# A change to a kernel

A Trainium2 kernel in raw Bass. Each change is traced through the code before it is run; then its result is given, and at the end why.

## The inputs

From the reference program:

~~~python
D_MODEL = 1024
BATCH = 1
SEQ = 2048
DEPTH = 2
EPS = 1e-6
GLA_HEADS = 4
GLA_DK = 64
GLA_DV = 128
GLA_GATE_RANK = 16
GLA_TAU = 16.0
GLA_CHUNK = 64
GLA_WIDTH = GLA_HEADS * GLA_DV
MLA_HEADS = 4
MLA_Q_RANK = 256
MLA_KV_RANK = 128
MLA_NOPE = 128
MLA_ROPE = 64
MLA_V = 128
MLA_QBLOCK = 128
MLA_WIDTH = MLA_HEADS * MLA_V
ROPE_THETA = 10000.0
SG_GROUPS = 8
SG_WIDTH = 2 * D_MODEL
SG_CHUNK = 128
N_EVEN = (DEPTH + 1) // 2
N_ODD = DEPTH // 2
EVEN_SPLITS = (GLA_HEADS * GLA_DK, GLA_HEADS * GLA_DK, GLA_WIDTH, GLA_GATE_RANK, GLA_GATE_RANK, GLA_WIDTH,
               MLA_Q_RANK, MLA_KV_RANK, MLA_ROPE, MLA_WIDTH)
EVEN_IN = sum(EVEN_SPLITS)
ODD_IN = 3 * SG_WIDTH
kernel_name = "hybrid_gla_mla_gmlp_encoder"
_drawn_inputs = setup_inputs
def setup_inputs(seed: int = 0) -> dict:
    key = jax.random.key(seed)
    ks = jax.random.split(key, 32)
    nrm = lambda k, shape, s: jax.random.normal(k, shape, jnp.float32) * s
    gain = lambda k, shape: 1.0 + nrm(k, shape, 0.02)
    D = D_MODEL
    x = nrm(ks[0], (BATCH, SEQ, D), 1.0)
    c = nrm(ks[1], (BATCH, D), 1.0)
    positions = jnp.arange(SEQ, dtype=jnp.int32)[None, :] + jax.random.randint(ks[2], (BATCH, 1), 0, 1024, jnp.int32)
    return {
        "x": x,
        "c": c,
        "positions": positions,
        "w_mod": nrm(ks[3], (DEPTH, D, 3 * D), 0.5 * D ** -0.5),
        "b_mod": nrm(ks[4], (DEPTH, 3 * D), 0.1),
        "g_pre": gain(ks[5], (DEPTH, D)),
        "g_post": gain(ks[6], (DEPTH, D)),
        "w_in_e": nrm(ks[7], (N_EVEN, D, EVEN_IN), D ** -0.5),
        "gla_w_gate_f": nrm(ks[8], (N_EVEN, GLA_GATE_RANK, GLA_HEADS * GLA_DK), GLA_GATE_RANK ** -0.5),
        "gla_b_gate_f": nrm(ks[9], (N_EVEN, GLA_HEADS * GLA_DK), 0.5),
        "gla_w_gate_b": nrm(ks[10], (N_EVEN, GLA_GATE_RANK, GLA_HEADS * GLA_DK), GLA_GATE_RANK ** -0.5),
        "gla_b_gate_b": nrm(ks[11], (N_EVEN, GLA_HEADS * GLA_DK), 0.5),
        "gla_g_norm": gain(ks[12], (N_EVEN, GLA_DV)),
        "mla_g_q": gain(ks[13], (N_EVEN, MLA_Q_RANK)),
        "mla_w_uq": nrm(ks[14], (N_EVEN, MLA_Q_RANK, MLA_HEADS * (MLA_NOPE + MLA_ROPE)), MLA_Q_RANK ** -0.5),
        "mla_g_kv": gain(ks[15], (N_EVEN, MLA_KV_RANK)),
        "mla_w_ukv": nrm(ks[16], (N_EVEN, MLA_KV_RANK, MLA_HEADS * (MLA_NOPE + MLA_V)), MLA_KV_RANK ** -0.5),
        "w_out_e": nrm(ks[17], (N_EVEN, GLA_WIDTH + MLA_WIDTH, D), (GLA_WIDTH + MLA_WIDTH) ** -0.5),
        "w_in_o": nrm(ks[18], (N_ODD, D, ODD_IN), D ** -0.5),
        "sg_g_norm": gain(ks[19], (N_ODD, SG_WIDTH)),
        "sg_b_norm": nrm(ks[20], (N_ODD, SG_WIDTH), 0.02),
        "sg_w_s": nrm(ks[21], (N_ODD, SG_GROUPS, SG_CHUNK, SG_CHUNK), SG_CHUNK ** -0.5),
        "sg_b_s": 1.0 + nrm(ks[22], (N_ODD, SG_GROUPS, SG_CHUNK), 0.1),
        "w_out_o": nrm(ks[23], (N_ODD, SG_WIDTH, D), SG_WIDTH ** -0.5),
    }
def setup_inputs(seed=0):
    import zlib
    import numpy as np
    out = dict(_drawn_inputs(seed))
    spreads = {}
    factors = {'g_pre': 3.381,
     'g_post': 6.079,
     'gla_g_norm': 8.0,
     'mla_g_q': 8.0,
     'mla_g_kv': 8.0,
     'sg_g_norm': 8.0,
     'sg_b_norm': 8.0,
     'sg_b_s': 2.708}
    for name, (base, spread) in spreads.items():
        noise = np.random.default_rng([zlib.crc32(name.encode()), seed]).standard_normal(out[name].shape)
        drawn = base * np.exp(spread * noise) if base else spread * noise
        out[name] = __import__('jax').numpy.asarray(drawn.astype(out[name].dtype))
    for name, factor in factors.items():
        out[name] = (out[name] * factor).astype(out[name].dtype)
    return out
~~~

## The kernel

This version passes the check below. Parts that the changes do not touch are left out, as marked.

~~~python
from contextlib import ExitStack
import numpy as np
import concourse.bass as bass
from concourse import mybir
F32 = mybir.dt.float32
F32R = mybir.dt.float32r
I32 = mybir.dt.int32
ALU = mybir.AluOpType
ACT = mybir.ActivationFunctionType
AX = mybir.AxisListType.X
ds = bass.ds
P = 128
D = 1024
S = 2048
KD = D // P
NT = S // P
NB = S // 512
EPS = 1e-6
TAU = 16.0
# ... lines 20 to 35 left out
C_SLOT = {**{T_GK + n: C_KQ + n for n in range(4)}, **{T_GV + n: C_V + n for n in range(4)},
# ... lines 37 to 42 left out
def emit(nc, a, out):
# ... lines 44 to 56 left out
    with ExitStack() as ctx:
        def sem(name):
            return ctx.enter_context(nc.semaphore(name))
        def at(name, off, shape, dt=F32):
            return nc.alloc_sbuf_tensor_at(name, shape, dt, offset=off)
        K = 1024
# ... lines 63 to 116 left out
        def gate_rows(sp):
            for l in range(2):
                sp.dma_start(gate[:, l, :], a["gpost"][l:l + 1, :].broadcast_to([P, D])).then_inc(s_gp, 16)
# ... lines 120 to 158 left out
        def norm_load(sp, l, groups):
            src = a["x"] if l == 0 else x1
            for g in groups:
# ... lines 162 to 169 left out
                dst = xt[:, g % 2, :, :] if l == 0 else (xt4 if g == 4 else xt5)[:, :, :]
                sp.dma_start(dst, src[q * 512:(q + 1) * 512, :].rearrange("(t p) d -> p t d", p=P)
# ... lines 172 to 184 left out
        def h_block(m):
            return (m % 8, slice((m // 8 % 4) * 512, (m // 8 % 4 + 1) * 512))
# ... lines 187 to 190 left out
        def norm_act(act, m):
# ... lines 192 to 194 left out
            if k % 2 == 0:
# ... lines 196 to 198 left out
                act.activation(nt(l)[:, m % 4, :], PS[:, h_bank(m), :], ACT.Identity, bias=mod_b[:, l, k:k + 1],
                               scale=mod_a[:, l, k:k + 1]).then_inc(s_h32[0], 1)
                act.activation(hTh[:, k, b], PS[:, h_bank(m), :], ACT.Identity, bias=mod_b[:, l, k:k + 1],
                               scale=mod_a[:, l, k:k + 1]).then_inc(s_hh, 1)
# ... lines 203 to 205 left out
        def norm_pool_front(pool, g):
            for p in range(2):
                c = slice(32 + 4 * (g % 2) + 2 * p, 34 + 4 * (g % 2) + 2 * p)
                r = slice(40 + 4 * (g % 2) + 2 * p, 42 + 4 * (g % 2) + 2 * p)
# ... lines 210 to 258 left out
        def tile_split(pool, g, h, s, w):
# ... lines 260 to 263 left out
            pool.tensor_tensor(hi, w[0][:, s, :], zero[:, 0:1].broadcast_to([P, D]), ALU.add).then_inc(s_whi, 1)
            pool.wait_ge(s_whi, g + 1)
            pool.tensor_tensor(lo, w[0][:, s, :], hi.bitcast(F32), ALU.subtract).then_inc(s_wlo, 1)
        def tile_block(pe, s, tb, bank, w, normed=None):
            b = slice(tb * 512, (tb + 1) * 512)
# ... lines 269 to 283 left out
        def proj_store(sp, j):
            g, tb = BLOCKS[j]
            sp.wait_ge(s_pev, j + 1)
            if g in C_SLOT:
                dst = chnk[4 * tb:4 * tb + 4, :, C_SLOT[g], :].rearrange("t p c -> p t c")
                sp.dma_start(dst, pev[:, j % 2, :].rearrange("p (t c) -> p t c", t=4)).then_inc(s_pst[j % 2], 16)
# ... lines 290 to 398 left out
        NG = 8
        UNITS = [(n, 2 * half + u) for n in (2, 3, 0, 1) for half in range(2) for u in range(2)]
        def gates_load(sp):
            sp.wait_ge(s_tp, 32)
            sp.wait_ge(s_hl, 32)
            for dst, src in ((gw2[:, :], a["w2"]), (gb2[:, :], a["b2"]), (ggn[:, :], a["gnorm"]),
                             (gmask[:, :], a["cst"][:, C_MASK:C_INVF])):
                sp.dma_start(dst, src).then_inc(s_gc, 16)
# ... lines 407 to 424 left out
        def gates_act(act, i):
# ... lines 426 to 428 left out
            for u in range(2):
                act.wait_ge(s_gl, 2 * i + u + 1)
                act.activation(gt1[:, u, :], PS[:, 2 + 2 * (i % 2) + u, :], ACT.Abs, bias=gb2[:, n:n + 1]).then_inc(s_ga, 1)
            act.wait_ge(s_ga, 6 * i + 2)
            act.activation(gt1[:, :, :], gt1[:, :, :], ACT.Exp, scale=-1.0).then_inc(s_ga, 2)
            act.wait_ge(s_ga, 6 * i + 4)
            act.activation(gt1[:, :, :], gt1[:, :, :], ACT.Ln, bias=1.0).then_inc(s_ga, 2)
# ... lines 436 to 494 left out
        s_las = [sem("s_las0"), sem("s_las1")]
# ... lines 496 to 513 left out
        def level_store(sp, y):
# ... lines 515 to 517 left out
            sp.dma_start(gla_a[t, :, 2 * p:2 * p + 2, :], l_att[:, p, :, :]).then_inc(s_las[p], 16)
        def level_distances(dve, y):
# ... lines 520 to 525 left out
            for l, w in enumerate(LEVELS):
# ... lines 527 to 533 left out
                dve.tensor_tensor(x[:, :, :, 0, :], mid0.unsqueeze(3).broadcast_to([P, 2, n, w]), fe[:, :, :, 0, :], ALU.subtract
                                  ).then_inc(s_mf, 1)
                dve.tensor_tensor(x[:, :, :, 1, :], ef[:, :, :, 1, :], mid1.unsqueeze(3).broadcast_to([P, 2, n, w]), ALU.subtract
                                  ).then_inc(s_mf, 1)
        def level_exp(act, y):
            act.wait_ge(s_mf, 2 * NLV * (y + 1))
            x = xa[:, y % 2].rearrange("p d l c -> p (d l c)")
            act.activation(x, x, ACT.Exp, scale=1.0 / TAU).then_inc(s_mx, 1)
        def level_products(dve, y):
# ... lines 543 to 545 left out
            dve.tensor_tensor(xa[:, p], xa[:, p], l_kq[:, t % 2 * 2 + p].unsqueeze(2).broadcast_to([P, 2, NLV, P]), ALU.mult
                              ).then_inc(s_mq, 1)
        def level_pe(pe, y):
# ... lines 549 to 554 left out
            for l in range(NLV + 1):
                o = (l - 1) % (NLV + 1) * HB
                for b in range(2):
                    mine = slice(HB * b, HB * b + HB)
                    its = slice(HB * (1 - b), HB * (2 - b)) if l == 0 else mine
                    for h in range(2):
                        r = slice(DK * h, DK * h + DK)
# ... lines 562 to 565 left out
        def level_sums(dve, y):
# ... lines 567 to 571 left out
            dve.tensor_tensor(x, PS[:, 2 + 2 * p:4 + 2 * p, 0:NLV * HB], gmask[:, :].unsqueeze(1).broadcast_to([P, 2, NLV * HB]),
# ... lines 573 to 579 left out
            if t:
                dve.wait_ge(s_las[p], 16 * t)
            for b in range(2):
                mine = slice(HB * b, HB * b + HB)
                dve.tensor_tensor(l_att[mine, p, :, mine], x[mine, :, 0:HB], x[mine, :, 2 * HB:3 * HB], ALU.add).then_inc(s_ma, 1)
        def level_across(act, y):
            t, p = y // 2, y % 2
            act.wait_ge(s_mm, y + 1)
            if t:
                act.wait_ge(s_las[p], 16 * t)
            for b in range(2):
                mine = slice(HB * b, HB * b + HB)
# ... lines 592 to 631 left out
        def back_factors(act, n):
            act.wait_ge(s_bl[1], 16 * (n + 1))
            act.activation(et[:, :, :], et[:, :, :], ACT.Exp, scale=1.0 / TAU).then_inc(s_bx, 1)
# ... lines 635 to 672 left out
        def back_contribution(pe, n):
# ... lines 674 to 677 left out
            for h in range(GH):
                r = slice(DK * (h % 2), DK * (h % 2) + DK)
# ... lines 680 to 683 left out
        def proj_sp(sp):
# ... lines 685 to 692 left out
            proj_load(sp, 6)
            proj_store(sp, 8 + NG)
            gates_store(sp, NG - 1)
            for tp in ((0, 0), (0, 1)):
                level_fe(sp, *tp)
            level_kq(sp, 0, 0)
            level_fe(sp, 1, 0)
            for y in range(NU):
                j, n = 17 + 2 * y, y - Y_BACK
                if y and y % 2 == 0 and j // 4 + 2 < N_TILES:
                    proj_load(sp, j // 4 + 2)
                if 0 <= n < NT - 1:
                    back_store_s(sp, n)
# ... lines 706 to 712 stand in the diff
                        main_fk(sp, t)
                proj_store(sp, j)
                if y == NU - 1:
                    level_store(sp, y - 3)
                    for t in range(2):
                        main_att(sp, t)
                    main_vs(sp, 1)
                if n == -1:
                    back_load(sp, 0)
                    back_decay(sp, 0)
                if y == 0:
                    for tp in ((0, 1), (1, 0)):
                        level_kq(sp, *tp)
# ... lines 726 to 745 left out
        def proj_act(act):
# ... lines 747 to 752 left out
            for y in range(NU):
# ... lines 754 to 764 left out
                if y == NU - 1:
# ... lines 766 to 768 left out
                    main_turned(act, 0)
# ... lines 770 to 784 left out
                if y:
                    level_products(dve, y - 1)
                if n >= 0:
                    back_turned(dve, n)
                if y >= 2:
                    level_sums(dve, y - 2)
                if n == -2:
                    back_start(dve)
                if n >= -1 and n + 1 < NT:
                    back_weighted(dve, n + 1)
            level_products(dve, NU - 1)
        def proj_pool(pool):
# ... lines 797 to 803 stand in the diff
        def proj_pe(pe):
            for i in range(NG):
                proj_block(pe, 8 + i)
                if i:
                    gates_pe(pe, i - 1)
            proj_block(pe, 8 + NG)
            gates_pe(pe, NG - 1)
            for y in range(NU):
                j, n = 17 + 2 * y, y - Y_BACK
                proj_block(pe, j)
                if n >= 0:
                    back_turn(pe, n)
# ... lines 816 to 821 left out
        M0 = H0
# ... lines 823 to 844 left out
        krl = at("krl", M0 + 103 * K, [P, S], F32R)
        kr32 = at("kr32", M0 + 103 * K, [P, S])
        wqh = at("wqh", M0 + 111 * K, [P, 2, D], F32R)
        wql = at("wql", M0 + 119 * K, [P, 2, D], F32R)
        cq32 = at("cq32", M0 + 127 * K, [P, 2, S])
        cql = at("cql", M0 + 127 * K, [P, 2, S], F32R)
        cqh = at("cqh", M0 + 143 * K, [P, 2, S], F32R)
        wq = at("wq", M0 + 79 * K, [P, 2, 512])
        wqn = at("wqn", M0 + 83 * K, [P, MH, QR])
        wkn = at("wkn", M0 + 190 * K, [P, MH, KVR])
        nst = at("nst", M0 + 159 * K, [P, 2, 512])
        rst = at("rst", M0 + 163 * K, [P, 2, 512])
# ... lines 857 to 866 stand in the diff
        mturn0 = at("mturn0", M0 + 149 * K, [P, 512])
        wv = at("wv", M0 + 188 * K, [P, MH * MV])
        wvh = at("wvh", M0 + 192 * K, [P, MH * MV], F32R)
        wvl = at("wvl", M0 + 194 * K, [P, MH * MV], F32R)
        mcol = at("mcol", X0 + 69 * K + 576, [P, 8])
# ... lines 872 to 877 stand in the diff
        s_krl, E_krl = s_gst, 32 * NG
        s_krd, E_krd = s_gcum, 4 * NG
        s_pw = sem("s_pw")
        s_pkv, E_pkv = s_gmin, 4 * NG
        s_pwh = sem("s_pwh")
        s_pwl, E_pwl = s_ga, 6 * NG
        s_psq = sem("s_psq")
        s_pss = sem("s_pss")
        s_pr = sem("s_pr")
        s_prb = sem("s_prb")
        s_pn = sem("s_pn")
        s_ph = sem("s_ph")
# ... lines 890 to 893 left out
        s_qd = sem("s_qd")
# ... lines 895 to 908 left out
        s_mrb = sem("s_mrb")
        s_mor = sem("s_mor")
        s_mgz = sem("s_mgz")
        s_mst = [sem("s_mst0"), sem("s_mst1")]
        s_mzl, E_mzl = s_ll, 16 * NT
        s_mla, E_mla = s_lk, 16 * NT // 2
        s_wqr, E_wqr = s_bl[0], 32 * NT
        s_fold, E_fold = s_bl[1], 16 * NT
        def blk(tb):
            return slice(tb * 512, (tb + 1) * 512)
        Q_COL = {1: 0, 3: 1, 4: 4, 5: 6, 6: 2, 7: 5, 8: 7, 9: 3}
        Q_ORD = {n: o for o, n in enumerate(Q_COL)}
# ... lines 921 to 927 stand in the diff
            return 3 + (10 * tb + n + 1) % 3
        def lat_read(pe, g):
            tb, n = divmod(g, 10)
            if n == 0:
                pe.wait_ge(s_pr, 2 * tb + 2)
            elif n == 2:
                pe.wait_ge(s_pn, tb + 1)
            elif n in NOPE_USE:
                pe.wait_ge(s_qa, 4 * tb + NOPE_USE.index(n) + 1)
            else:
                pe.wait_ge(s_qd, 6 * tb + {4: 1, 5: 2, 7: 4, 8: 5}[n])
        def lat_load(sp, tb):
            if tb >= 2:
# ... lines 941 to 950 stand in the diff
            sp.dma_start(mcol[:, 5:6], a["gkv"]).then_inc(s_rot, 16)
        def lat_weights(sp):
            sp.dma_start(wqn[:, :, :], a["wqn"]).then_inc(s_pw, 16)
            sp.dma_start(wkn[:, :, :], a["wkn"]).then_inc(s_pw, 16)
            sp.dma_start(wq[:, :, :], a["wq"]).then_inc(s_wqr, 16)
        def rope_keys(sp, tb):
            if tb:
                sp.wait_ge(s_krl, E_krl + 80 * tb)
            for dst, to, src, n in ((kr32, 0, 0, 64), (kr32, 64, 0, 64), (krs, 0, 32, 32), (krs, 32, 0, 64), (krs, 96, 0, 32)):
                sp.dma_start(dst[to:to + n, blk(tb)], projT[T_GA, O_RKR + src:O_RKR + src + n, blk(tb)]).then_inc(s_krl, 16)
        def nope_store(act, tb, n):
            m = 4 * tb + n
            act.wait_ge(s_qa, m + 1)
            act.dma_start(q_all[:, n * S + tb * 512:n * S + (tb + 1) * 512], nst[:, n % 2, :]).then_inc(s_qn[n % 2], 16)
        def rope_store(sp, tb, r):
            sp.wait_ge(s_qd, 6 * tb + 3 * r + 3)
            for h in range(2):
# ... lines 968 to 975 stand in the diff
                lat_load(sp, 2 + t // 4)
            for r in range(2):
                if t >= 4 + r and (t - r) % 4 == 0:
                    rope_store(sp, (t - r) // 4 - 1, r)
        def fold_pe(pe):
            pe.wait_ge(s_pw, 32)
            pe.wait_ge(s_mm, NU)
            pe.wait_ge(s_mb, NU)
            for k in range(2):
                for h in range(MH):
                    mm = pe.matmul(PS[:, 3 + 2 * k, h * KVR:(h + 1) * KVR], wqn[:, h, k * P:(k + 1) * P], wkn[:, h, :],
                                   start=True, stop=True)
                mm.then_inc(s_fold, 1)
        def lat_weights_act(act):
            act.wait_ge(s_rot, 48)
            act.wait_ge(s_wqr, E_wqr + 16)
            for k in range(2):
                act.activation(wqh[:, k, 512:], wq[:, k, :], ACT.Identity, bias=zero[:, 0:1], scale=mcol[:, 3 + k:4 + k]).then_inc(s_pwh, 1)
            main_turned(act, 1)
            for k in range(2):
                act.wait_ge(s_fold, E_fold + k + 1)
                act.activation(wqh[:, k, 0:512], PS[:, 3 + 2 * k, :], ACT.Identity, bias=zero[:, 0:1], scale=mcol[:, 3 + k:4 + k]
                               ).then_inc(s_pwh, 1)
        def lat_weights_dve(dve):
            dve.wait_ge(s_rot, 48)
            for k in range(2):
                dve.wait_ge(s_pwh, k + 1)
                dve.scalar_tensor_tensor(wql[:, k, 512:], wq[:, k, :], mcol[:, 3 + k:4 + k], wqh[:, k, 512:].bitcast(F32),
                                         ALU.mult, ALU.subtract).then_inc(s_pwl, 1)
            for k in range(2):
                dve.wait_ge(s_pwh, k + 3)
                dve.scalar_tensor_tensor(wql[:, k, 0:512], PS[:, 3 + 2 * k, :], mcol[:, 3 + k:4 + k], wqh[:, k, 0:512].bitcast(F32),
                                         ALU.mult, ALU.subtract).then_inc(s_pwl, 1)
        def lat_act(act, t):
            tb, ph = t // 4, t % 4
            if ph == 0 and 1 <= tb:
                act.wait_ge(s_krd, E_krd + 4 * (tb - 1) + 3)
                act.activation(krh[:, blk(tb - 1)], kr32[:, blk(tb - 1)], ACT.Copy).then_inc(s_ph, 1)
            if t == 0:
                lat_weights_act(act)
            if ph == 0 and tb < NB:
                act.wait_ge(s_pl[tb % 2], 32 * (tb // 2 + 1))
                if tb:
                    act.wait_ge(s_pss, tb)
# ... lines 1020 to 1035 stand in the diff
            if t == 5:
                act.wait_ge(s_pkv, E_pkv + 16)
                act.activation(wvh[:, :], wv[:, :], ACT.Copy).then_inc(s_pwh, 1)
        def lat_evict(act, t):
            if 2 <= t:
                m = t - 2
                tb, n = m // 4, NOPE_USE[m % 4]
                act.wait_ge(s_qp, 8 * tb + Q_ORD[n] + 1)
                if m >= 2:
                    act.wait_ge(s_qn[m % 2], 16 * (m // 2))
                act.activation(nst[:, m % 2, :], PS[:, l_bank(tb, n), :], ACT.Copy).then_inc(s_qa, 1)
        def lat_dve(dve, t):
            tb, ph = t // 4, t % 4
            if t == 0:
                lat_weights_dve(dve)
            if ph == 0 and 1 <= tb:
                b = blk(tb - 1)
                dve.wait_ge(s_ph, 3 * tb)
                dve.tensor_tensor(krl[:, b], kr32[:, b], krh[:, b].bitcast(F32), ALU.subtract).then_inc(s_krd, 1)
            if ph == 0 and tb < NB:
                b = blk(tb)
                dve.wait_ge(s_ph, 3 * tb + 1)
                dve.wait_ge(s_psq, 2 * tb + 2)
                dve.tensor_tensor(cql[:, :, b], cq32[:, :, b], cqh[:, :, b].bitcast(F32), ALU.subtract).then_inc(s_plo, 1)
            if ph == 1 and tb < NB:
                r = slice(4 * tb, 4 * tb + 4)
                dve.wait_ge(s_pss, tb + 1)
                dve.tensor_scalar(rq2[:, 0, r], PS[:, l_bank(tb, 0), 0:4], 1.0 / QR / SM_SCALE ** 2, EPS / SM_SCALE ** 2, ALU.mult,
                                  ALU.add).then_inc(s_pr, 1)
                dve.tensor_scalar(rq2[:, 1, r], PS[:, l_bank(tb, 0), 4:8], 1.0 / KVR, EPS, ALU.mult, ALU.add).then_inc(s_pr, 1)
            if ph == 2 and tb < NB:
                dve.wait_ge(s_prb, tb + 1)
                dve.scalar_tensor_tensor(ck32[:, blk(tb)], ck32[:, blk(tb)], mcol[:, 5:6], PS[:, l_bank(tb, 2), :], ALU.mult, ALU.mult
                                         ).then_inc(s_pn, 1)
# ... lines 1070 to 1076 stand in the diff
                dve.tensor_tensor(kr32[:, b], kr32[:, b], krs[:, b], ALU.add).then_inc(s_krd, 1)
                dve.wait_ge(s_ph, 3 * tb + 2)
                dve.tensor_tensor(ckl[:, b], ck32[:, b], ckh[:, b].bitcast(F32), ALU.subtract).then_inc(s_plo, 1)
            if t == 6:
                dve.wait_ge(s_pwh, 5)
                dve.tensor_tensor(wvl[:, :], wv[:, :], wvh[:, :].bitcast(F32), ALU.subtract).then_inc(s_pwl, 1)
            if 1 <= t <= NT:
                tb, ph = lat_phase(t)
                r = ph - 3
                if r >= 0:
                    n = SWAP_USE[r]
                    dve.wait_ge(s_qp, 8 * tb + Q_ORD[n] + 1)
                    if r:
                        dve.wait_ge(s_qd, 6 * tb + 3)
                    elif tb:
                        dve.wait_ge(s_qd, 6 * tb)
                    dve.tensor_tensor(rsw[:, r, :], PS[:, l_bank(tb, n), :], sinb[:, tb % 2, :], ALU.mult).then_inc(s_qd, 1)
                    dve.wait_ge(s_qd, 6 * tb + 3 * r + 2)
                    dve.tensor_tensor(rst[:, r, :], rst[:, r, :], rsw[:, r, :], ALU.add).then_inc(s_qd, 1)
                if 0 <= r + 1 < 2:
                    r, n = r + 1, ROT_USE[r + 1]
# ... lines 1098 to 1121 stand in the diff
            elif k == 2:
                pool.tensor_scalar(turn[:, :], ang, float(1 / (2 * np.pi)), magic, ALU.mult, ALU.add).then_inc(s_ang, 1)
            elif k == 3:
                pool.tensor_scalar(turn[:, :], turn[:, :], -magic, None, ALU.add).then_inc(s_ang, 1)
            elif k == N_ANG - 1:
                pool.tensor_scalar(ang, ang, lim, -lim, ALU.min, ALU.max).then_inc(s_ang, 1)
            elif k % 2 == 0:
                pool.tensor_scalar(mturned[:, :], turn[:, :], -(c1, c2, c3)[k // 2 - 2], None, ALU.mult).then_inc(s_ang, 1)
# ... lines 1130 to 1140 stand in the diff
                pool.wait_ge(s_pr, 2 * tb + 2)
                pool.tensor_tensor(r, r, negh[:, 0:8].rearrange("p (a b) -> p a b", a=2), ALU.pow).then_inc(s_pk, 1)
        def lat_pe(pe, t, part):
            if not 1 <= t <= NT:
                return
            tb, ph = lat_phase(t)
            for n in LAT_USES[ph][part]:
                bank = PS[:, l_bank(tb, n), :]
                if 10 * tb + n >= 3:
                    lat_read(pe, 10 * tb + n - 3)
                if n == 0:
                    pe.wait_ge(s_psq, 2 * tb + 2)
                    for u in range(4):
                        tok = slice(u * P, (u + 1) * P)
# ... lines 1155 to 1158 left out
                elif n == 2:
                    pe.wait_ge(s_pk, tb + 1)
                    for u in range(4):
                        mm = pe.matmul(bank[:, u * P:(u + 1) * P], rq2[:, 1, 4 * tb + u:4 * tb + u + 1].broadcast_to([P, P]),
                                       ident[:, :], start=True, stop=True)
                    mm.then_inc(s_prb, 1)
                else:
# ... lines 1166 to 1169 left out
                    c = slice(Q_COL[n] * P, (Q_COL[n] + 1) * P)
                    for k in range(2):
                        pe.matmul(bank, wqh[:, k, c], cqh[:, k, blk(tb)], start=(k == 0), stop=False)
                        pe.matmul(bank, wqh[:, k, c], cql[:, k, blk(tb)], start=False, stop=False)
                        mm = pe.matmul(bank, wql[:, k, c], cqh[:, k, blk(tb)], start=False, stop=(k == 1))
# ... lines 1175 to 1181 left out
        def main_att(sp, t):
            for u in range(2):
                sp.wait_ge(s_las[u], 16 * (t + 1))
# ... lines 1185 to 1189 left out
        def main_factors(act, t):
# ... lines 1191 to 1195 left out
            act.activation(m_x[p][:, 0, :, :], m_fe[s][:, 0], ACT.Exp, scale=1.0 / TAU).then_inc(s_msx, 1)
            for h in range(2):
                act.activation(m_x[p][:, 1, h, :], m_fe[s][:, 1, h, :], ACT.Exp, bias=gtots[:, 2 + h, t:t + 1],
                               scale=-1.0 / TAU).then_inc(s_msx, 1)
                act.activation(m_x[p][:, 2, h, :], m_fe[s][:, 0, h, :], ACT.Exp, bias=gtots[:, h, t:t + 1],
                               scale=-1.0 / TAU).then_inc(s_msx, 1)
        def main_sp(sp):
# ... lines 1203 to 1208 left out
                main_att(sp, t)
            def load_z(t):
                if t >= 4:
                    sp.wait_ge(s_mgz, t - 3)
                sp.dma_start(m_z[t % 4][:, :, :], chnk[t, :, C_Z:C_Z + 4, :]).then_inc(s_mzl[t % 4], 16)
            def store(t):
                sp.wait_ge(s_mgz, t + 1)
                sp.dma_start(mixT[0:GH, :, t * P:(t + 1) * P].rearrange("h p c -> p h c"), og[:, t % 2, :, :]
                             ).then_inc(s_mst[t % 2], 16)
            lat_load(sp, 0)
            level_store(sp, NU - 2)
            for j in (NBLK - 2, NBLK - 1):
                stored(sp, j)
# ... lines 1222 to 1228 stand in the diff
            load_z(2)
            load_z(3)
            lat_load(sp, 1)
            sp.dma_start(wv[:, :], a["wvl"].rearrange("p h c -> p (h c)")).then_inc(s_pkv, 16)
            for u in range(2):
                sp.wait_ge(s_las[u], 16 * NT)
            for t in range(NT + 2):
                if t + 4 < NT:
                    load(t + 4)
                if t >= 2:
                    store(t - 2)
                    if t + 2 < NT:
                        load_z(t + 2)
# ... lines 1242 to 1248 left out
        def first_queries(sp):
            sp.wait_ge(s_pss, NB)
# ... lines 1251 to 1253 left out
            for u in range(2):
                query_load(sp, u, slice(u * P, (u + 1) * P))
        def main_turned(act, t):
            act.wait_ge(s_mkt, t + 1)
            if t >= 2:
                act.wait_ge(s_mc, t - 1)
            act.activation(m_kT[t % 2][:, :], PS[:, 6, 0:2 * P], ACT.Copy).then_inc(s_mkT, 1)
        def main_act(act):
            def squares(t):
                act.wait_ge(s_mo, t + 1)
                if t:
                    act.wait_ge(s_mss, t)
                act.activation(osq[:, :], PS[:, o_bank(t), :], ACT.Square).then_inc(s_mos, 1)
            def normed(t):
                act.wait_ge(s_mrr, 2 * t + 2)
                if t:
                    act.wait_ge(s_mrb, t)
                for h in range(GH):
                    op = act.activation(onr[:, h * P:(h + 1) * P], PS[:, o_bank(t), h * P:(h + 1) * P], ACT.Identity,
# ... lines 1273 to 1280 stand in the diff
                lat_evict(act, t)
                if 1 <= t <= NT:
                    squares(t - 1)
                if t >= 2:
                    nope_store(act, (t - 2) // 4, (t - 2) % 4)
                if t and t + 1 < NT:
# ... lines 1287 to 1292 stand in the diff
            dve.memset(m_st[:, 0, :, :], 0.0).then_inc(s_gm, 1)
            dve.tensor_scalar(ggn[:, :], ggn[:, :], float(DK) ** -0.5, None, ALU.mult).then_inc(s_gm, 1)
            dve.wait_ge(s_gm, 8)
            def q_states(t):
                s = t % 4
                dve.wait_ge(s_msx, t * 5 + 5)
                if t >= 2:
                    dve.wait_ge(s_mo, t - 1)
                for e in range(2):
                    r = slice(DK * e, DK * e + DK)
                    dve.tensor_tensor(qf[t % 2][r, :, e:GH:2, :],
                                      m_kq[s][r, :, 1].unsqueeze(1).broadcast_to([DK, 2, 2, P]),
                                      m_x[t % 2][r, 0:2], ALU.mult).then_inc(s_mqf, 1)
            def state(t):
                dve.wait_ge(s_mc, t + 1)
                if t:
                    dve.wait_ge(s_mo, t)
                    dve.wait_ge(s_ms, 2 * t)
                for p in range(2):
                    dve.scalar_tensor_tensor(m_st[:, 1 - t % 2, p, :], m_st[:, t % 2, p, :], gtot[:, p, t:t + 1],
                                             PS[:, 7, p * DV:(p + 1) * DV], ALU.mult, ALU.add).then_inc(s_ms, 1)
# ... lines 1314 to 1321 left out
            def gated(t):
                dve.wait_ge(s_mrb, t + 1)
                dve.wait_ge(s_mzl[t % 4], E_mzl + 16 * (t // 4 + 1))
                if t >= 2:
                    dve.wait_ge(s_mst[t % 2], 16 * (t // 2))
                dve.scalar_tensor_tensor(og[:, t % 2, :, :].rearrange("p h c -> p (h c)"), PS[:, n_bank(t), :], ggn[:, 0:1],
                                         m_z[t % 4][:, :, :].rearrange("p h c -> p (h c)"), ALU.mult, ALU.mult).then_inc(s_mgz, 1)
            q_states(0)
            for y in range(NU - 2, NU):
                level_sums(dve, y)
            for t in range(NT + 2):
                if 1 <= t <= NT:
# ... lines 1334 to 1343 stand in the diff
                pool.wait_ge(s_msx, t * 5 + 5)
                if t >= 2:
                    pool.wait_ge(s_mkt, t - 1)
                pool.tensor_tensor(m_kf[:, t % 2, :, :], m_kq[t % 4][:, :, 0], m_x[t % 2][:, 2, :, :], ALU.mult).then_inc(s_mkf, 1)
            def rstd(t):
                pool.wait_ge(s_mrr, 2 * t + 1)
                pool.tensor_tensor(ocol[:, t % 2, :], ocol[:, t % 2, :], negh[:, 0:GH], ALU.pow).then_inc(s_mrr, 1)
            k_state(0)
            for t in range(NT + 2):
                if 1 <= t <= NT:
                    rstd(t - 1)
                if t + 1 < NT:
# ... lines 1356 to 1360 left out
        def main_pe(pe):
# ... lines 1362 to 1364 left out
            def turn(t):
# ... lines 1366 to 1371 left out
            def contribution(t):
# ... lines 1373 to 1377 left out
                for h in range(GH):
                    r = slice(DK * (h % 2), DK * (h % 2) + DK)
# ... lines 1380 to 1411 left out
            turn(0)
            level_pe(pe, NU - 1)
            for t in range(NT + 1):
# ... lines 1415 to 1419 left out
                if t == 0:
                    turn(1)
                    fold_pe(pe)
                if t + 1 < NT and t:
                    turn(t + 1)
# ... lines 1425 to 1450 left out
        def piece_pe(pe, n):
            if n >= 2:
                pe.wait_ge(s_kl, n - 1)
            bank, tok = PS[:, 6 + n % 2, :], slice(n * P, (n + 1) * P)
# ... lines 1455 to 1480 left out
        s_oa, E_oa = s_bk, NT
        s_mlg = sem("s_mlg")
        s_rb = sem("s_rb")
        s_rz = sem("s_rz")
        s_ast = sem("s_ast")
        NP_ = NT // 2
        def heads(eng, step):
            for h in range(MH):
                step(h, 0)
                with eng.Fori(1, NP_) as i:
                    step(h, i)
        def mod1_start(pool):
            for u in range(2):
                pool.wait_ge(s_qn[u], 32 * NB)
                pool.wait_ge(s_qr[u], 32 * NB)
            pool.wait_ge(s_sin, E_sin + 3 * NB)
            pool.memset(macc1[:, :], 0.0).then_inc(s_mz, 1)
            pool.memset(maccg[:, :], 0.0).then_inc(s_mz, 1)
        def mod1_rows(sp):
            sp.wait_ge(s_mz, 3)
            sp.dma_start(macc1[0:1, :], a["bmod"][1:2, :]).then_inc(s_gp, 16)
            sp.dma_start(maccg[0:1, :], a["bmod"][0:1, 2 * D:]).then_inc(s_gp, 16)
        def mod1_load(sp, h, i, u):
            l, c = (0, 2 * D + u * 512) if h == MH - 1 else (1, (2 * h + u) * 512)
            sp.wait_ge(s_macc, i * 2 + (h * NT + u + 2 * KD - 1))
            sp.dma_start(mw1[:, u, :], a["wmod"][l:l + 1, ds(i * P, P), c:c + 512].rearrange("a p f -> (a p) f")).then_inc(s_mw[u], 16)
        def mod1_sum(dve, h, i, u):
            acc = maccg[:, u * 512:(u + 1) * 512] if h == MH - 1 else macc1[:, (2 * h + u) * 512:(2 * h + u + 1) * 512]
            dve.wait_ge(s_mw[u], i * 16 + 16 * (h * NP_ + KD // 2 + 1))
            dve.wait_ge(s_macc, i * 2 + (h * NT + u + 2 * KD - 1))
            if h == 0 and isinstance(i, int) and i == 0 and u == 0:
                dve.wait_ge(s_gp, 80)
            dve.scalar_tensor_tensor(acc, mw1[:, u, :], cvec[:, ds(i, 1)], acc, ALU.mult, ALU.add).then_inc(s_macc, 1)
        def mod1_pe(pe):
# ... lines 1515 to 1517 left out
            for bank, src in ((1, macc1[:, 2 * D:2 * D + 512]), (2, macc1[:, 2 * D + 512:]), (3, maccg[:, 0:512])):
                mm = pe.matmul(PS[:, bank, :], ones[:, :], src, start=True, stop=True)
# ... lines 1520 to 1529 left out
        def attn_pe(pe):
            def scores(h, N, u, banks):
                pe.wait_ge(s_q, N * 3 + 9)
                for b in banks:
                    pe.wait_ge(s_exp, N * 4 + b + 1)
                    o, c = PS[:, b, :], blk(b)
# ... lines 1536 to 1540 left out
            def turn(N, u, c):
# ... lines 1542 to 1554 left out
            def values(h, I, c):
# ... lines 1556 to 1560 left out
                for k in range(4 * c, 4 * c + 4):
                    tok = slice(k * P, (k + 1) * P)
# ... lines 1563 to 1565 left out
            def step(h, i):
# ... lines 1567 to 1570 left out
                for u in range(2):
                    N = i * 2 + (h * NT + u)
                    def turn_if(c):
                        if u or not opening:
                            turn(N - 1, 1 - u, c)
# ... lines 1576 to 1617 left out
            pe.wait_ge(s_qa, 4 * NB)
            pe.wait_ge(s_qd, 6 * NB)
            pe.wait_ge(s_plo, 2 * NB)
            pe.wait_ge(s_pwl, E_pwl + 5)
            pe.wait_ge(s_krd, E_krd + 4 * NB)
            heads(pe, step)
            for p in range(2):
                for c in (2 * p, 2 * p + 1):
                    turn(MH * NT - 1, 1, c)
# ... lines 1627 to 1633 left out
        def attn_act(act):
            def exps(N, i, u, b):
# ... lines 1636 to 1638 left out
                act.activation(pb_[:, u, blk(b)], PS[:, b, :], ACT.Exp, bias=nm[:, u:u + 1],
                               scale=rq2[:, 0, ds(i * 2 + u, 1)], accum_out=rs4[:, u, b:b + 1]).then_inc(s_exp, 1)
# ... lines 1641 to 1681 left out
            act.wait_ge(s_qa, 4 * NB)
            act.wait_ge(s_krd, E_krd + 4 * NB)
            act.wait_ge(s_plo, 2 * NB)
# ... lines 1685 to 1687 left out
        def attn_dve(dve):
# ... lines 1689 to 1703 left out
            def los(N, u, c):
                dve.wait_ge(s_hi, N * 4 + c + 1)
                o = slice(4 * c, 4 * c + 4), slice(u * P, (u + 1) * P)
# ... lines 1707 to 1768 left out
        def query_split(pool, N, I, u, used=True):
# ... lines 1770 to 1772 left out
            pool.tensor_tensor(qsl[:, u, 0:3:2, :], qraw[:, u, :, :],
                               zero[:, 0:1].unsqueeze(1).broadcast_to([P, 2, P]), ALU.add).then_inc(s_q, 1)
# ... lines 1775 to 1780 left out
        def attn_pool(pool):
            def split(N, I, u):
                query_split(pool, N, I, u)
            def diagonal(N, I, u):
# ... lines 1785 to 1787 left out
                pool.tensor_tensor(diag[:, u, :], ident[:, :], rinv[:, u:u + 1].broadcast_to([P, P]), ALU.mult).then_inc(s_dg, 1)
                pool.wait_ge(s_dg, N * 3 + 7)
                pool.tensor_tensor(dgh[:, u, :], diag[:, u, :], zero[:, 0:1].broadcast_to([P, P]), ALU.add).then_inc(s_dg, 1)
# ... lines 1791 to 1799 left out
        def attn_sp(sp):
            for u in range(2):
                sp.wait_ge(s_qn[u], 32 * NB)
                sp.wait_ge(s_qr[u], 32 * NB)
# ... lines 1804 to 1874 left out
        def out_sp(sp, l, out, between=None, before=None, after=None):
# ... lines 1876 to 1948 left out
        def out_act(act, l, between=None, after=None):
# ... lines 1950 to 1966 left out
            def squares(t, i, u, bank=None):
# ... lines 1968 to 1971 left out
                act.activation(o["y"][:, u, :], PS[:, b:b + 2, :].rearrange("p b f -> p (b f)"), ACT.Square,
                               scale=D ** -0.5, accum_out=ossq[:, u:u + 1]).then_inc(s_osq, 1)
# ... lines 1974 to 2045 left out
        def out_pe(pe, l):
# ... lines 2047 to 2049 left out
            for k in range(OK[l]):
# ... lines 2051 to 2053 left out
                for t in (0, 2, 3, 1) if l and k == 0 else range(O_G):
# ... lines 2055 to 2058 left out
                    tok = slice(t * P, (t + 1) * P)
                    for half in range(2):
                        o, f = PS[:, 2 * t + half, :], slice(half * 512, half * 512 + 512)
# ... lines 2062 to 2070 left out
            def tile(t, u):
# ... lines 2072 to 2077 left out
                for k in range(OK[l]):
                    for half in range(2):
                        o, c = PS[:, 4 * u + half, :], slice(half * 512, half * 512 + 512)
# ... lines 2081 to 2224 left out
        def v_pe(pe):
            def tile(n, p):
                t = v_tile(n, p)
                pe.wait_ge(s_vev, n * NT + p + 1)
                tok, o = slice(t * P, (t + 1) * P), PS[:, p % 2, :]
# ... lines 2230 to 2323 left out
        def part_sums(pool):
            pool.wait_ge(s_hl, 64)
            for half in range(2):
                for kk in range(4):
# ... lines 2328 to 2332 left out
                    def sum_(n, dst, x, y, op, after=0):
                        if after:
                            pool.wait_ge(s_tq, E_tq + first + after)
                        pool.tensor_tensor(dst, x, y, op).then_inc(s_tq, 1)
# ... lines 2337 to 2393 left out
        def w_part(k, part):
            return wc[:, k, part, :, :].rearrange("p a c -> p (a c)")
        PIECES = ((0, 0), (1, 0), (1, 1), (0, 1))
        def pair_load(sp, j, ahead, wait=True, ns=range(4)):
# ... lines 2398 to 2435 left out
        def uz_sp(sp):
# ... lines 2437 to 2489 left out
            for dst, src in ((sbs[:, :], a["sgbs"].broadcast_to([P, SG_G * P])), (sgg[:, :], a["sgg"]), (sgb[:, :], a["sgb"])):
                sp.dma_start(dst, src).then_inc(s_zc, 16)
# ... lines 2492 to 2515 left out
        def uz_act(act):
            for k in range(2, 7):
                pair_hi(act, (0, 0, 0), 0, k)
            def unit(j):
# ... lines 2520 to 2539 left out
                for t in range(NT // 2):
                    n = NT // 2 * h + t
                    act.activation(vm[:, t, :], vm[:, t, :], ACT.Identity, bias=vnm[:, n:n + 1], scale=vrs[:, n:n + 1]
# ... lines 2543 to 2573 left out
        def uz_dve(dve):
            def unit(j):
# ... lines 2576 to 2607 left out
                for b in range(2):
                    dve.wait_ge(s_zmx, E_zmx + cnt(j, 2, b + 1))
                    dve.scalar_tensor_tensor(mT[:, b, :].rearrange("p (t i) -> p t i", t=4),
                                             PS[:, b, :].rearrange("p (t i) -> p t i", t=4), sgg[:, c],
                                             sbias[:, :].unsqueeze(1).broadcast_to([P, 4, P]), ALU.mult, ALU.add
# ... lines 2613 to 2783 left out
def lay_out(x, c, positions, w_mod, b_mod, g_pre, g_post, w_in_e, gla_w_gate_f, gla_b_gate_f,
# ... lines 2785 to 2814 left out
    return {
        "x": c_(x[0]), "cvec": c_(c[0].reshape(KD, P).T), "pos": c_(positions),
# ... lines 2817 to 2840 left out
~~~

## The check

Each version is built for the chip and then run in the instruction-level simulator with its race detector on. The run must end, and the outputs must be finite and agree with the reference within bounds. A version can fail by a data race, a semaphore race, a deadlock, NaN or inf, wrong values, a read of memory that it has not written, or a refusal by the build. The simulator fills memory that was never written with NaN and refuses most reads of bytes that still belong to an earlier tile. The race detector takes semaphore waits and drains, with what follows from them, as order. Queue order serves between TensorE's matmuls and transposes, except in the row-tile case below; on another engine it does not order a compute instruction's write after an earlier compute instruction's read, whatever the distance. It also counts as data races, when nothing orders them, two engines on one PSUM bank and 32-partition quadrant, reads included; two matmuls from different row tiles of one tiling mode into one bank and quadrant; and two Pool instructions in which different Q7 cores both read or both write the same 16 partitions, the cores being counted from each operand's start partition. A wait on an engine's compute instruction covers its earlier compute instructions. Most reads of SBUF or PSUM bytes last written under another tensor's name are refused, padding included.

## Change 1, to the kernel above

~~~diff
--- before.py
+++ after.py
@@ -706,7 +706,7 @@
                 if y == NU - 3:
                     sp.wait_ge(s_wlo, N_TILES)
                     lat_consts(sp)
-                    pos_load(sp, 0)
+                    pos_load(sp)
                 if y == NU - 1:
                     sp.wait_ge(s_pb, 8 + NBLK - 2)
                     for t in range(2):
@@ -797,7 +797,7 @@
             for g in range(2, N_TILES):
                 proj_split(pool, g)
             for k in range(N_ANG):
-                lat_angle(pool, 0, k)
+                lat_angle(pool, k)
             pool.wait_ge(s_pb, 8 + NBLK - 2)
             for p in range(2):
                 pool.memset(qf[p][:, :, :, :], 0.0).then_inc(s_gm, 1)
@@ -857,10 +857,9 @@
         rsw = at("rsw", M0 + 167 * K, [P, 2, 512])
         cosb = at("cosb", M0 + 171 * K, [P, 2, 512])
         sinb = at("sinb", M0 + 175 * K, [P, 2, 512])
-        turns = at("turns", M0 + 179 * K, [P, 512])
-        mturn = at("mturn", M0 + 181 * K, [P, 512])
-        absb = at("absb", M0 + 183 * K, [P, 512])
-        posi = at("posi", M0 + 185 * K, [P, 512], I32)
+        cosq = at("cosq", M0 + 179 * K, [P, 512])
+        sinq = at("sinq", M0 + 181 * K, [P, 2, 512])
+        absq = at("absq", M0 + 185 * K, [P, 512])
         pos0 = at("pos0", M0 + 145 * K, [P, 512], I32)
         ang0 = at("ang0", M0 + 145 * K, [P, 512])
         turns0 = at("turns0", M0 + 147 * K, [P, 512])
@@ -872,6 +871,7 @@
         rq2 = at("rq2", M0 + 196 * K + 32, [P, 2, NT])
         s_rot = sem("s_rot")
         s_pos, E_pos = s_gc, 80
+        E_trn = E_pos + 16 * NB
         s_ang = sem("s_ang")
         s_sin, E_sin = s_gl, 2 * NG
         s_pl = [sem("s_pl0"), sem("s_pl1")]
@@ -921,7 +921,6 @@
         NOPE_USE, ROT_USE, SWAP_USE = (1, 3, 6, 9), (4, 7), (5, 8)
         LAT_USES = {1: ((0,), (1,)), 2: ((2, 3), (4,)), 3: ((5,), (6, 7)), 4: ((8,), (9,))}
         N_ANG = 11
-        POS_AT = {3: 2, 7: 3}
         def lat_phase(t):
             return (t - 1) // 4, (t - 1) % 4 + 1
         def l_bank(tb, n):
@@ -941,10 +940,22 @@
                 sp.wait_ge(s_pl[tb % 2], 32)
             sp.dma_start(cq32[:, :, blk(tb)], projT[T_CQ:T_CQ + 2, :, blk(tb)].rearrange("n p c -> p n c")).then_inc(s_pl[tb % 2], 16)
             sp.dma_start(ck32[:, blk(tb)], projT[T_CKV, :, blk(tb)]).then_inc(s_pl[tb % 2], 16)
-        def pos_load(sp, tb):
+        def pos_load(sp):
+            for tb in range(NB):
+                sp.dma_start(pos0[32 * tb:32 * tb + 32, :], a["pos"][:, blk(tb)].broadcast_to([32, 512])).then_inc(s_pos, 16)
+        def turned_load(sp, tb):
+            src = slice(32 * tb, 32 * tb + 32)
             if tb:
-                sp.wait_ge(s_ang, N_ANG * (tb - 1) + 1)
-            sp.dma_start((posi if tb else pos0)[:, :], a["pos"][:, blk(tb)].broadcast_to([P, 512])).then_inc(s_pos, 16)
+                sp.wait_ge(s_pos, E_trn + 128 * tb)
+            else:
+                sp.wait_ge(s_sin, E_sin + 4)
+            if tb >= 2:
+                sp.wait_ge(s_qd, 6 * (tb - 1))
+                sp.wait_ge(s_krd, E_krd + 4 * (tb - 1))
+            for q in range(4):
+                dst = slice(32 * q, 32 * q + 32)
+                sp.dma_start(cosb[dst, tb % 2, :], cosq[src, :]).then_inc(s_pos, 16)
+                sp.dma_start(sinb[dst, tb % 2, :], sinq[src, q % 2, :]).then_inc(s_pos, 16)
         def lat_consts(sp):
             sp.dma_start(mcol[:, 0:3], a["cst"][:, C_INVF:C_N]).then_inc(s_rot, 16)
             sp.dma_start(mcol[:, 3:5], a["gq"]).then_inc(s_rot, 16)
@@ -968,8 +979,8 @@
                 c = (2 * r + h) * S + tb * 512
                 sp.dma_start(q_rot[:, c:c + 512], rst[h * ROPE:(h + 1) * ROPE, r, :]).then_inc(s_qr[r], 16)
         def lat_sp(sp, t):
-            if t in POS_AT:
-                pos_load(sp, POS_AT[t])
+            if t % 4 == 1 and t // 4 < NB:
+                turned_load(sp, t // 4)
             if t % 4 == 1 and 0 < t // 4 < NB:
                 rope_keys(sp, t // 4)
             if t in (2, 6):
@@ -1020,16 +1031,15 @@
                 act.activation(sqq[:, :, :], cq32[:, :, blk(tb)], ACT.Square).then_inc(s_psq, 1)
                 act.activation(sqk[:, :], ck32[:, blk(tb)], ACT.Square).then_inc(s_psq, 1)
                 act.activation(cqh[:, :, blk(tb)], cq32[:, :, blk(tb)], ACT.Copy).then_inc(s_ph, 1)
-            if tb < NB and ph == (1 if tb else 2):
-                act.wait_ge(s_ang, N_ANG * (tb + 1))
-                if tb >= 2:
-                    act.wait_ge(s_qd, 6 * (tb - 1))
-                    act.wait_ge(s_krd, E_krd + 4 * (tb - 1))
-                ang = cosb[:, tb % 2, :] if tb else ang0[:, :]
-                act.activation(sinb[:, tb % 2, :], ang, ACT.Sin, scale=mcol[:, 1:2]).then_inc(s_sin, 1)
-                act.activation(absb[:, :], ang, ACT.Abs).then_inc(s_sin, 1)
-                act.wait_ge(s_sin, E_sin + 3 * tb + 2)
-                act.activation(cosb[:, tb % 2, :], absb[:, :], ACT.Sin, bias=mcol[:, 2:3], scale=-1.0).then_inc(s_sin, 1)
+            if t == 1:
+                act.wait_ge(s_ang, N_ANG)
+                for u in range(2):
+                    act.wait_ge(s_las[u], 16 * NT)
+                act.activation(sinq[:, 0, :], ang0[:, :], ACT.Sin, scale=-1.0).then_inc(s_sin, 1)
+                act.activation(sinq[:, 1, :], ang0[:, :], ACT.Sin).then_inc(s_sin, 1)
+                act.activation(absq[:, :], ang0[:, :], ACT.Abs).then_inc(s_sin, 1)
+                act.wait_ge(s_sin, E_sin + 3)
+                act.activation(cosq[:, :], absq[:, :], ACT.Sin, bias=mcol[:, 2:3], scale=-1.0).then_inc(s_sin, 1)
             if ph == 3 and tb < NB:
                 act.wait_ge(s_pn, tb + 1)
                 act.activation(ckh[:, blk(tb)], ck32[:, blk(tb)], ACT.Copy).then_inc(s_ph, 1)
@@ -1070,7 +1080,7 @@
             if ph == 3 and tb < NB:
                 b = blk(tb)
                 dve.wait_ge(s_krl, E_krl + 80 * (tb + 1))
-                dve.wait_ge(s_sin, E_sin + 3 * tb + 3)
+                dve.wait_ge(s_pos, E_trn + 128 * (tb + 1))
                 dve.tensor_tensor(kr32[:, b], kr32[:, b], cosb[:, tb % 2, :], ALU.mult).then_inc(s_krd, 1)
                 dve.tensor_tensor(krs[:, b], krs[:, b], sinb[:, tb % 2, :], ALU.mult).then_inc(s_krd, 1)
                 dve.wait_ge(s_krd, E_krd + 4 * tb + 2)
@@ -1098,24 +1108,20 @@
                     dve.wait_ge(s_qp, 8 * tb + Q_ORD[n] + 1)
                     if tb:
                         dve.wait_ge(s_qr[r], 32 * tb)
-                    dve.wait_ge(s_sin, E_sin + 3 * tb + 3)
+                    dve.wait_ge(s_pos, E_trn + 128 * (tb + 1))
                     dve.tensor_tensor(rst[:, r, :], PS[:, l_bank(tb, n), :], cosb[:, tb % 2, :], ALU.mult).then_inc(s_qd, 1)
-        def lat_angle(pool, tb, k):
+        def lat_angle(pool, k):
             magic = float(np.float32(1.5 * 2 ** 23))
             c1 = 6.28125
             c2 = float(np.float32(np.round((2 * np.pi - c1) * 2 ** 20) / 2 ** 20))
             c3 = float(np.float32(2 * np.pi - c1 - c2))
             lim = float(np.nextafter(np.float32(np.pi), np.float32(0)))
-            ang = cosb[:, tb % 2, :] if tb else ang0[:, :]
-            turn, mturned = (turns, mturn) if tb >= 2 else (turns0, mturn0)
+            ang, turn, mturned = ang0[:, :], turns0, mturn0
             if k == 0:
-                pool.wait_ge(s_pos, E_pos + 16 * (tb + 1))
-                if tb >= 2:
-                    pool.wait_ge(s_qd, 6 * (tb - 1))
-                    pool.wait_ge(s_krd, E_krd + 4 * (tb - 2) + 2)
-                pool.tensor_copy(ang, (posi if tb else pos0)[:, :]).then_inc(s_ang, 1)
+                pool.wait_ge(s_pos, E_trn)
+                pool.tensor_copy(ang, pos0[:, :]).then_inc(s_ang, 1)
                 return
-            pool.wait_ge(s_ang, N_ANG * tb + k)
+            pool.wait_ge(s_ang, k)
             if k == 1:
                 pool.wait_ge(s_rot, 48)
                 pool.tensor_tensor(ang, ang, mcol[:, 0:1].broadcast_to([P, 512]), ALU.mult).then_inc(s_ang, 1)
@@ -1130,11 +1136,6 @@
             else:
                 pool.tensor_tensor(ang, ang, mturned[:, :], ALU.add).then_inc(s_ang, 1)
         def lat_pool(pool, t):
-            if t >= 2:
-                tb, part = (t + 2) // 4, (t + 2) % 4
-                if tb < NB and part < 3:
-                    for k in range(4 * part, min(4 * part + 4, N_ANG)):
-                        lat_angle(pool, tb, k)
             if t % 4 == 1 and t // 4 < NB:
                 tb = t // 4
                 r = rq2[:, :, 4 * tb:4 * tb + 4]
@@ -1222,7 +1223,6 @@
             load_z(0)
             load(2)
             level_store(sp, NU - 1)
-            pos_load(sp, 1)
             load_z(1)
             rope_keys(sp, 0)
             load(3)
@@ -1273,8 +1273,6 @@
                                         bias=zero[:, 0:1], scale=ocol[:, t % 2, h:h + 1])
                 op.then_inc(s_mor, 1)
             for t in range(NT + 2):
-                if 1 < t < NT:
-                    main_turned(act, t)
                 if t == 0:
                     for y in range(NU - 2, NU):
                         level_across(act, y)
@@ -1287,6 +1285,8 @@
                     main_factors(act, t + 1)
                 if 1 <= t <= NT:
                     normed(t - 1)
+                if t and t + 1 < NT:
+                    main_turned(act, t + 1)
                 lat_act(act, t)
         def main_dve(dve):
             dve.wait_ge(s_pb, 8 + NBLK)
@@ -1334,10 +1334,10 @@
                     mean(t - 1)
                 if t >= 2:
                     gated(t - 2)
+                if t < NT - 1:
+                    state(t)
                 if t + 1 < NT:
                     q_states(t + 1)
-                if t < NT - 1:
-                    state(t)
                 lat_dve(dve, t)
         def main_pool(pool):
             def k_state(t):
~~~

### Trace

1. The diff, hunk by hunk.
- SP at y == NU-3: `pos_load(sp)` replaces `pos_load(sp, 0)`.
- Pool prologue: `lat_angle(pool, k)` for 11 values of k.
- Allocation: turns, mturn, absb and posi go. cosq (M0+179K, 2K), sinq (181K, 4K) and absq (185K, 2K) come.
- `E_trn = E_pos + 16 * NB` = 80 + 64 = 144.
- POS_AT goes.
- `pos_load` becomes four 32-partition DMAs; new `turned_load` issues eight SBUF-to-SBUF DMAs per tb on s_pos.
- lat_sp calls turned_load at t = 1, 5, 9, 13.
- lat_act: three s_sin increments per tb become four, once, at t == 1.
- DVE: two waits move from s_sin to s_pos.
- lat_angle loses tb; lat_pool loses its angle work.
- main_sp loses `pos_load(sp, 1)`.
- main_act: main_turned moves to the end of the previous trip.
- main_dve: state(t) now stands before q_states(t+1).

2. Are the positions complete before Pool reads them? Each of the four DMAs fills partitions 32tb to 32tb+31 of pos0, +16 each, so s_pos goes from 80 to 144. Pool does `pool.wait_ge(s_pos, E_trn)`, the full sum, so no partial completion can satisfy it. The next s_pos increments come from turned_load(0), which waits for ACT's Sin, which itself waits for `s_ang` 11. No foreign increment can meet the 144.

3. The angle chain: k = 0 increments s_ang to 1, and k waits for k thereafter, up to 11. k == 1 also waits for s_rot 48, whose three loads come from lat_consts ahead of pos_load. ang0, turns0 and mturn0 are at 145K, 147K and 149K, written under their own names. This closes at `pool.wait_ge(s_ang, k)`.

4. Space and aliasing: cosq spans 179-181K, sinq 181-185K, absq 185-187K, and wv begins at 188K. There is no overlap among them. The level buffers' addresses are left out; ACT waits for both s_las at 16*NT, which implies the last level stores and the DVE and ACT writes they read. ang0 at 145K lies in cqh[:, 0, blk(1)] (cqh starts at 143K). ACT writes that block at t = 4. Its three readers on ACT are counted by s_sin, and `act.wait_ge(s_sin, E_sin + 3)` before the last Sin covers them; Pool's reads in lat_angle are covered by `act.wait_ge(s_ang, N_ANG)`, so write-after-read is ordered.

5. Values: sinq[:, 0] is sin(-ang), sinq[:, 1] is sin(ang). turned_load takes q % 2, so partitions 0-31 and 64-95 get minus, the others plus. krs rows 0-31 hold source rows 32-63, so minus is the rotate-half sign. The old sign came from mcol[:, 1:2], whose contents are left out. cosb and sinb get all 128 partitions from four copies. The frequency column must repeat every 32 partitions; the tables with 64 rope dims and duplicated halves are consistent with that.

6. turned_load by hand. tb = 0 (t = 1): waits s_sin E+4, then s_pos reaches 144 + 128 = 272. DVE at t = 3 waits for E_trn + 128 = 272. tb = 1 (t = 5): waits for 272, then reaches 400. tb = 2 (t = 9): waits for 400, s_qd 6 and s_krd E+4, which are all slot 0's readers of tb 0. tb = 3: 528, s_qd 12, s_krd E+8, then 656. Every wait names a full sum, and the next batch is held until the previous one is complete. The Trainium skill's page on DMA bandwidth and descriptors warns that two DMAs sharing a semaphore can fill each other's count; these waits leave no such mix.

7. Does the moved main_turned cover the same set? Tile 0 is in proj_act, tile 1 in lat_weights_act at t = 0. The new line at t = 1 does tile 2, at t = 7 tile 8, at t = 14 tile 15, and at t = 15 the condition 16 < 16 fails. For tile 2 it waits s_mkt 3, s_mc 1. PE issues turn(2) in its trip 1, which needs Pool's k_state(2) and so main_factors(2), placed earlier in ACT's trip 1. No cycle.

8. DVE order: state(t) waits s_mc t+1, that is contribution(t), and s_mo t. contribution(t) needs m_kT of t, which ACT now makes in trip t-1. q_states(t+1) feeds PE's outputs of t+1. normed(t-1) needs mean(t-1), still ahead of state(t). At t = 0, turn(1) and contribution(0) need nothing from q_states(1). PE's exact order is partly left out, but no printed line closes a cycle.

9. Removed increments: who still counts s_sin? Before, s_sin received 3 per tb for four tb, so 12 over E_sin. Printed waits on it: lat_act (E+3, reached), turned_load (E+4, reached), and in mod1_start, untouched by the diff:
`pool.wait_ge(s_sin, E_sin + 3 * NB)`.
NB = S // 512 = 4, so the wait needs E_sin + 12.

10. Can E_sin + 12 be reached? The new ACT block runs only under `if t == 1:` and increments four times, by 1 each: E_sin + 1, +2, +3, +4. s_sin is s_gl, whose gate increments end at 2*NG = E_sin. No other printed line increments it. An unseen alias past this point would have to be based at E_sin + 12 in the passing code, and nothing printed shows one. Pool therefore stands at E_sin + 4, eight short, for ever.

11. What hangs behind it: Pool never reaches `pool.memset(macc1...)` or the maccg memset with their s_mz increments. SP's mod1_rows waits `sp.wait_ge(s_mz, 3)`, and DVE's mod1_sum waits s_gp 80. Pool's query_split and diagonal work for attention comes through the same queue. The run cannot end, whatever the schedule.

12. Weighing: the range of accesses up to the attention phase closes, with the riskiest (the copies into reused cosb slots) closed by the s_qd and s_krd waits. Some risk of an earlier race stays under left-out level buffer addresses, but it is only possible, whereas the stale s_sin count is certain. Forecast: the run stops in a deadlock at mod1_start.

Verdict before the run: it deadlocks (chance of passing: 3 in 100).

### Result

The version deadlocked.

~~~text
DeadlockException: Deadlock detected!
simulate(): machine quiescent with 21 timeline(s) still parked — deadlock:
  The program has branches, so an instruction said to be still to come may never run.
  Core 0: PL is stuck at I-3101 (Memset, kernel.py:1497): s_gl (Sem132
~~~

## Trying a fix

Steps 9 and 10 found it: the message, cut after `s_gl`, parks Pool at the `macc1` Memset of line 1497, whose stale count is E_sin + 12. The wait can name the new total, E_sin + 4; no other printed wait keeps the old count.

~~~diff
--- before.py
+++ after.py
@@ -1494,5 +1494,5 @@
                 pool.wait_ge(s_qn[u], 32 * NB)
                 pool.wait_ge(s_qr[u], 32 * NB)
-            pool.wait_ge(s_sin, E_sin + 3 * NB)
+            pool.wait_ge(s_sin, E_sin + 4)
             pool.memset(macc1[:, :], 0.0).then_inc(s_mz, 1)
             pool.memset(maccg[:, :], 0.0).then_inc(s_mz, 1)
~~~

ACT's four increments meet the new count, and it still covers the last Sin. The copies out of `cosq` and `sinq` are covered through DVE's wait for `s_pos` 656, `s_qd`, and the stores behind `s_qr`. The risk lies in what the stop hid: a left-out user of `s_gc`, `s_gl` or `s_ang` with an old total, or values if the frequency column does not repeat every 32 partitions. A pass is more likely. Chance of passing: 82 in 100.

The patched version passed the check.

The run confirms that a total of E_sin + 4 frees Pool and that no left-out user of `s_gc`, `s_gl` or `s_ang` stops the simulated run; the patched version was not run on a chip. The patch cures the fault: the wait stays, still after the last Sin, with no overlap and no part of the change given up. The reordered `main_turned` and `state(t)` were not tested alone.

## Why change 1 failed

The rule comes from the code: a wait must be reachable by the increments that remain. Before the change, three increments for each of four blocks met the target exactly, so Pool's memsets came after ACT's last sine.

A chip would be harmed too: the Trainium skill's page on debugging hangs names unsatisfiable semaphore waits as a usual cause of hangs. Not run.

The trace in hindsight. The forecast was right. Steps 9 and 10 decided it, and they hold. Step 5 rests on a guess about the frequency column and on the left-out contents of `mcol`; steps 4 and 8 rest partly on left-out level buffers and PE lines. The pass of the patched version, with only the wait's target changed, settles those doubts for the simulator. Step 11's reach past Pool is likely, since the message prints only the Pool wait. The possible earlier race mentioned in step 12 did not appear.

To carry over. When a change lowers how often a semaphore is incremented, list every wait on it in the whole kernel, aliases and later phases included, and compare each target with the new total.
